# A change to a kernel

A Trainium2 kernel in raw Bass. Each change is traced through the code before it is run; then its result is given, and at the end why.

## The inputs

From the reference program:

~~~python
D_MODEL = 1024
BATCH = 1
SEQ = 256
DEPTH = 2
MIX_WIDTH = D_MODEL
HEAD_DIM = 64
ATTN_WIDTH = D_MODEL // 2
N_Q_HEADS = ATTN_WIDTH // HEAD_DIM
N_KV_HEADS = N_Q_HEADS // 4
KV_WIDTH = N_KV_HEADS * HEAD_DIM
WINDOW = 128
BLOCK = 128
ROPE_THETA = 500000.0
ROPE_DIM = HEAD_DIM // 4
CONV_WIDTH = D_MODEL // 4
CONV_K = 3
POOL_WIDTH = D_MODEL // 4
POOL_WINDOWS = (2, 4, 8, 16)
POOL_GROUP = POOL_WIDTH // len(POOL_WINDOWS)
IN_WIDTH = ATTN_WIDTH + 2 * KV_WIDTH + 3 * CONV_WIDTH + POOL_WIDTH
IN_SPLITS = (ATTN_WIDTH,
             ATTN_WIDTH + KV_WIDTH,
             ATTN_WIDTH + 2 * KV_WIDTH,
             ATTN_WIDTH + 2 * KV_WIDTH + CONV_WIDTH,
             ATTN_WIDTH + 2 * KV_WIDTH + 2 * CONV_WIDTH,
             ATTN_WIDTH + 2 * KV_WIDTH + 3 * CONV_WIDTH)
PEER_HEADS = 8
PEER_NKEYS = 128
PEER_EXPERTS = PEER_NKEYS * PEER_NKEYS
PEER_QDIM = 256
PEER_TOPK = 16
PEER_CHUNK = 128
EPS = 1e-6
MASK_VALUE = -1e30
DEPTH_2 = 1
MIX_WIDTH_2 = D_MODEL
def setup_inputs(seed=0):
    out = dict(first_inputs(seed))
    for name, value in second_inputs(seed + 1).items():
        if name != "x":
            out[name + "_2"] = value
    return out
def setup_inputs(seed=0):
    import zlib
    import numpy as np
    out = dict(_drawn_inputs(seed))
    spreads = {}
    factors = {'norm1_g': 3.465,
     'norm2_g': 3.67,
     'q_norm_g': 8.0,
     'k_norm_g': 8.0,
     'attn_sink': 8.0,
     'mix_norm_w_2': 2.824,
     's5_lambda_re_2': 64.0,
     's5_lambda_im_2': 37.752,
     's5_log_dt_2': 38.032,
     's5_b_re_2': 52.384,
     's5_b_im_2': 52.056,
     's5_c_re_2': 54.224,
     's5_c_im_2': 52.008,
     'ssd_conv_b_2': 6.32,
     'ssd_d_2': 168.807,
     'ssd_norm_w_2': 4.289,
     'xa_norm_w_2': 8.0,
     'mem_norm_w_2': 8.0,
     'ffn_norm_w_2': 4.759,
     'ffn_conv_b_2': 33.946,
     'final_norm_w_2': 21.977}
    for name, (base, spread) in spreads.items():
        noise = np.random.default_rng([zlib.crc32(name.encode()), seed]).standard_normal(out[name].shape)
        drawn = base * np.exp(spread * noise) if base else spread * noise
        out[name] = __import__('jax').numpy.asarray(drawn.astype(out[name].dtype))
    for name, factor in factors.items():
        out[name] = (out[name] * factor).astype(out[name].dtype)
    return out
~~~

## The kernel

This version passes the check below. Parts that the changes do not touch are left out, as marked.

~~~python
import math
from contextlib import ExitStack
import concourse.bass as bass
from concourse import mybir
ALU = mybir.AluOpType
ACT = mybir.ActivationFunctionType
F32 = mybir.dt.float32
F32R = mybir.dt.float32r
I32 = mybir.dt.int32
U32 = mybir.dt.uint32
AX_X = mybir.AxisListType.X
P = 128
T = 256
TT = T // P
D = 1024
KD = D // P
DEPTH = 2
EPS = 1e-6
NEG = -1e30
SLOTS = 8
HIGHS = 4
U_PARAMS, N_PARAMS = 0, 2
U_ADA, N_ADA = 2, 16
U_IN, N_IN = 18, 14
U_ADB, N_ADB = 32, 32
U_OUT, N_OUT = 64, 8
U_WQ, N_WQ = 72, 16
U_EXP, N_EXP = 88, 256
PER_LAYER = U_EXP + N_EXP
# ... lines 30 to 39 left out
L_N1, L_N2, L_BADA, L_QG, L_KG, L_CONV, L_PSC, L_SINK = 0, 8, 16, 64, 65, 66, 72, 74
L_COLS = 90
# ... lines 42 to 47 left out
W_CW, W_CB, W_SN, W_SD, W_UD = _cols(56), _cols(14), _cols(6), _cols(6), _cols(2)
W_FW, W_FB = _cols(66), _cols(22)
W_LR, W_LI, W_DT = _cols(8), _cols(8), _cols(8)
W_DTB, W_ALOG = _cols(12), _cols(12)
W_COLS = _at
_at = 0
C_ID, C_ONE, C_BLK, C_ROT, C_TRI, C_CAUS = (_cols(128) for _ in range(6))
# ... lines 55 to 60 stand in the diff
    if i < 2 * AHEAD:
        return i if i < 2 else 2 * i - 2 - i % 2
    if i < 4 * AHEAD - 2:
        return 4 * ((i - 2 * AHEAD) // 2) + 4 + i % 2
    return i
def layer_stream(layer):
    first = layer * PER_LAYER
    parts = [("params", U_PARAMS, N_PARAMS), ("ada", U_ADA, N_ADA), ("in", U_IN, N_IN),
             ("adb", U_ADB, N_ADB - HOISTED), ("out", U_OUT, N_OUT), ("wq", U_WQ, N_WQ)]
# ... lines 70 to 77 stand in the diff
def hoisted_units(layer):
    own = [(layer * PER_LAYER + U_ADB + i, 16 + i) for i in range(N_ADB - HOISTED, N_ADB)]
    after = (layer + 1) * PER_LAYER
    rest = [(after + U_ADA + i, i) for i in range(N_ADA)] + [(after + U_ADB + i, 16 + i) for i in range(N_ADB - HOISTED)]
    return own + rest if layer + 1 < DEPTH else own
PLACES = [layer_stream(layer) for layer in range(DEPTH)]
STREAM = [u for units, _ in PLACES for u in units] + list(range(BASE2, UNITS))
STARTS = [sum(len(units) for units, _ in PLACES[:n]) for n in range(DEPTH + 1)]
# ... lines 86 to 88 left out
    def mark(self, ins, name):
        self.n[name] = self.n.get(name, 0) + 1
        ins.then_inc(self.sems(name), 1)
# ... lines 92 to 94 left out
    def wait(self, name, value):
        self.eng.wait_ge(self.sems(name), value)
def program(nc, wstream, consts, mixconst, crow, xT, memT, pos, vec2, s5b, s5c, wglu, wdt, out):
    ctx = ExitStack()
    with ctx:
        def sb(name, shape, dt=F32):
            return ctx.enter_context(nc.sbuf_tensor(name, shape, dt))
        def two(name, shape):
            at = -(-nc.sbuf_base // 32) * 32
# ... lines 104 to 107 left out
        def rounded(at, *shape):
            return nc.alloc_sbuf_tensor_at(f"part_at_{at}", [P, *shape], F32R, offset=arena_at + 4 * at)[:, :, :]
        RING, RING_LO = two("ring", [P, SLOTS, D])
        H, H_LO = two("normed", [P, KD, T])
        WK, WK_LO = two("work", [P, 2, D])
        HOT = nc.alloc_sbuf_tensor_at("one_hots", [P, HIGHS, D], F32, offset=-(-nc.sbuf_base // 32) * 32)
        RING_HI = sb("ring_hi", [P, HIGHS, D], F32R)
        H32 = WK[:, :, :].rearrange("p a (k t) -> p (a k) t", t=T)
        STAGE = HOT[:, HIGHS - 1, :].rearrange("p (s c) -> p s c", s=2)
        H_HI = sb("normed_hi", [P, KD, T], F32R)
        X = sb("residual", [P, KD, T])
        CST = sb("consts_sb", [P, C_COLS])
        LV = sb("layer_vectors", [P, L_COLS])
        PK = sb("pool_and_keys", [P, 512])
        MOD = sb("modulation", [P, 48])
# ... lines 123 to 128 stand in the diff
        CROW_KEPT = nc.dram_tensor("c_row_kept", (P, D), F32, kind="Internal").ap()
        RAW = [PK[:, 0:512], RS[:, 0:2, :].rearrange("p a t -> p (a t)"), J[:, 0:2, :].rearrange("p a t -> p (a t)")]
        loaded = [ctx.enter_context(nc.semaphore(f"loaded{i}")) for i in range(SLOTS)]
        units_used = ctx.enter_context(nc.semaphore("units_used"))
        pool_of = [ctx.enter_context(nc.semaphore(f"stage{i}")) for i in range(120)]
        named = {}
        def S(name):
            if name not in named:
                named[name] = pool_of[len(named)]
            return named[name]
# ... lines 139 to 144 left out
        def col(t, c):
            return t[:, c:c + 1]
        ident = CST[:, C_ID:C_ID + P]
        ones = CST[:, C_ONE:C_ONE + P]
        blk64 = CST[:, C_BLK:C_BLK + P]
        rot = CST[:, C_ROT:C_ROT + P]
# ... lines 151 to 155 left out
        class Arena:
# ... lines 157 to 172 left out
            def split(self, *shape):
# ... lines 174 to 177 left out
        def stream(sp, base, u0, u1):
            for n in range(base + u0, base + u1):
                sp.wait_ge(units_used, n - (SLOTS - 1))
                sp.dma_start(RING[:, n % SLOTS, :], wstream[STREAM[n]]).then_inc(loaded[n % SLOTS], 16)
        def arrived(eng, base, u):
            eng.wait_ge(loaded[u % SLOTS], base * (16 // SLOTS) + 16 * (u // SLOTS + 1))
        def used(base, u):
            return base + (u + 1)
        class Tiles:
            def __init__(self):
                self.n = 0
            def bank(self, pe):
                return self.bank_after(pe, "bank_emptied")
            def bank_after(self, pe, emptied):
                if self.n >= 4:
                    pe.wait_ge(S(emptied), self.n - 3)
                self.n += 1
                return 2 + (self.n - 1) % 4
            def linear(self, pe, base, u0, n, hi, lo, s0):
                for i in range(n):
                    b = self.bank(pe)
                    pe.wait_ge(S("split"), s0 + i + 1)
                    unit_product(pe, PS[:, b, 0:T], u0 + i, hi, lo).then_inc(units_used, 1)
        def parts_of(u):
            return RING_HI[:, u % HIGHS, :], RING_LO[:, u % SLOTS, :]
        def unit_product(pe, dst, u, hi, lo):
            w_hi, w_lo = parts_of(u)
            for k in range(KD):
                o = slice(k * P, (k + 1) * P)
                pe.matmul(dst, w_hi[:, o], hi[:, k, :], start=(k == 0), stop=False)
                pe.matmul(dst, w_hi[:, o], lo[:, k, :], start=False, stop=False)
                mm = pe.matmul(dst, w_lo[:, o], hi[:, k, :], start=False, stop=(k == KD - 1))
            return mm
# ... lines 211 to 219 left out
        def split_high(act, base, u, fresh):
            arrived(act.eng, base, u)
            if not fresh:
                act.eng.wait_ge(units_used, base + (u - HIGHS + 1))
# ... lines 224 to 228 left out
        def operand_high(act, hi, full, n, ready, name):
            for k in range(n):
                act.wait(ready, k + 1)
# ... lines 232 to 236 left out
        class Drain:
            def __init__(self, eng):
                self.eng, self.n = eng, 0
            def __call__(self):
                self.n += 1
                return 2 + (self.n - 1) % 4
        def norm_squares(act, src, sq, name):
            act(nc.scalar.activation(sq, src, ACT.Square), name + "_squares")
        def norm_sum(pe, sq, n, name, bank=1):
# ... lines 246 to 249 left out
        def norm_inverse(v, width, name, bank=1):
# ... lines 251 to 284 left out
        with nc.Block() as block:
            @block.sync
            def _(sp):
                sp.dma_start(CST[:, :], consts).then_inc(S("inputs"), 16)
                sp.dma_start(X[:, :, :], xT).then_inc(S("inputs"), 16)
                sp.dma_start(posi, pos).then_inc(S("inputs"), 16)
                for u in range(SLOTS):
                    sp.dma_start(RING[:, u, :], wstream[STREAM[u]]).then_inc(loaded[u], 16)
# ... lines 293 to 298 stand in the diff
                reduce_angle(v, red, ang, tmp)
                quarter_turn(v, red2, red, tmp)
            @block.scalar
            def _(sc):
                act = Steps(sc, S)
                act.wait("angle", 10)
                act(sc.activation(COSSIN[:, 0, :], red2, ACT.Sin), "tables")
                act(sc.activation(COSSIN[:, 1, :], red, ACT.Sin), "tables")
        end_of_block()
        at = {}
        for layer in range(DEPTH):
            base = STARTS[layer]
            place = PLACES[layer][1]
            S_ADA, S_IN, S_ADB, S_OUT, S_WQ, S_EXP = (place[n] for n in ("ada", "in", "adb", "out", "wq", "exp"))
            S_END = S_EXP + N_EXP
            a = Arena()
            CROW = a(D)
            MASK = a(512)
# ... lines 317 to 323 stand in the diff
            VP = a(2, 2, P)
            CU = a(2, T + 2)
            CY = a(2, T)
# ... lines 327 to 343 stand in the diff
                def _(pool):
                    pool.memset(VP, 0.0).then_inc(S("cleared"), 1)
                    pool.memset(CU, 0.0).then_inc(S("cleared"), 1)
                    pool.memset(PU, 0.0).then_inc(S("cleared"), 1)
                @block.tensor
                def _(pe):
# ... lines 350 to 408 stand in the diff
                    arrived(sc, base, 0)
                    sc.activation(LV[:, :], RING[:, 0, 0:L_COLS], ACT.Copy).then_inc(units_used, 1)
                    arrived(sc, base, 1)
                    sc.activation(PK[:, :], RING[:, 1, 0:512], ACT.Copy).then_inc(units_used, 1)
                    norm_squares(act, X[:, :, :], SQ, "n1")
                    norm_root(act, "n1")
                    if layer == 0:
                        act.wait("c_row", 16)
                        act(sc.activation(CROW, CROW, ACT.Silu), "c_act")
# ... lines 418 to 447 stand in the diff
                def _(dve):
                    v = Steps(dve, S)
                    dve.wait_ge(units_used, base + N_PARAMS)
# ... lines 451 to 469 stand in the diff
                    for i in range(HIGHS):
# ... lines 471 to 517 stand in the diff
                        v(dve.tensor_scalar(CY[:, i, :], CU[:, i, 0:T], w[0], None, ALU.mult), "conv")
# ... lines 519 to 525 stand in the diff
                        hi = T + 16 - lo
                        v(dve.tensor_tensor(dst[:, :, lo:hi], src[:, :, lo - m:hi - m], src[:, :, lo + n:hi + n],
                                            ALU.add), "pool")
                    for g, src in enumerate((P2, P4, P8, P16)):
# ... lines 530 to 575 stand in the diff
            Q = a(16, T)
            KS = a(32, P)
            V16 = a(32, 16)
            I16 = a(32, 16, dt=U32)
# ... lines 580 to 594 left out
            with nc.Block() as block:
                @block.sync
                def _(sp):
                    stream(sp, base, S_WQ + SLOTS, S_EXP)
                    def spill(p):
                        sp.wait_ge(S("ahead_gelu"), p + 1)
                        sp.dma_start(SPILL[layer, p], STAGE[:, p % 2, :]).then_inc(S(f"spilled{p % 2}"), 16)
# ... lines 602 to 606 left out
                    for q in range(2):
                        sp.wait_ge(S(f"spilled{q}"), 16 * (AHEAD // 2))
                @block.tensor
                def _(pe):
# ... lines 611 to 613 left out
                    def keys(h):
# ... lines 615 to 617 left out
                        for m in range(4):
                            tt, half = m // 2, m % 2
# ... lines 620 to 622 left out
                    for h in range(8):
                        for i in (2 * h, 2 * h + 1):
                            b = tiles.bank_after(pe, "q_copied")
                            pe.wait_ge(S("split"), i + 1)
                            unit_product(pe, PS[:, b, 0:T], S_WQ + i, H_HI, H_LO).then_inc(units_used, 1)
# ... lines 628 to 631 left out
                    def ahead():
                        for p in range(AHEAD):
                            if p >= 2:
                                pe.wait_ge(S("ahead_gelu"), p - 1)
                            for e in range(2):
                                u = S_EXP + 2 * p + e
                                arrived(pe, base, u)
                                for k in range(KD):
# ... lines 640 to 642 left out
                                    if k == KD - 1:
                                        mm.then_inc(units_used, 1)
                                    yield
                    first = ahead()
# ... lines 647 to 667 left out
                def _(sc):
# ... lines 669 to 674 left out
                    nxt = Drain(sc)
# ... lines 676 to 679 left out
                    for i in range(N_WQ):
                        sc.wait_ge(units_used, used(base, S_WQ + i))
# ... lines 682 to 688 left out
                    def ahead_gelu(p):
                        sc.wait_ge(units_used, used(base, S_EXP + 2 * p + 1))
# ... lines 691 to 792 left out
            with nc.Block() as block:
# ... lines 794 to 799 left out
                def _(sp):
                    def reload(p):
                        if p >= 3:
                            sp.wait_ge(S("weighted"), p - 2)
# ... lines 804 to 894 left out
                def _(dve):
                    def low(i, r):
                        dve.wait_ge(S("high"), r * SLOTS + (i + 1 - V0))
                        dve.tensor_tensor(RING_LO[:, i % SLOTS, :], RING[:, i % SLOTS, :],
                                          RING_HI[:, i % HIGHS, :].bitcast(F32), ALU.subtract).then_inc(S("split"), 1)
# ... lines 900 to 966 left out
        base = STARTS[DEPTH]
# ... lines 968 to 977 left out
        there, a.at = a.at, here
        SYQ = a(6, T)
        mix_at = a.at
        MIX = a(8, T)
        a.at = max(a.at, there)
# ... lines 983 to 988 left out
        there, a.at = a.at, here
        SQ = a(KD, T)
        a.at = there
# ... lines 992 to 1005 left out
        MIX_LO = rounded(mix_at, 8, T)
        with nc.Block() as block:
# ... lines 1008 to 1079 left out
                pe.wait_ge(S("bank_emptied"), tiles.n)
# ... lines 1081 to 1105 left out
            def _(sc):
# ... lines 1107 to 1121 left out
                nxt = Drain(sc)
# ... lines 1123 to 1144 left out
                for i in range(14):
                    act.wait("convolved", i + 1)
                    act.mark(sc.activation(XC[:, i, :], XC[:, i, :], ACT.Silu,
                                           bias=V2[:, W_CB + i:W_CB + i + 1]), "xbc")
# ... lines 1149 to 1165 left out
            def _(dve):
# ... lines 1167 to 1242 left out
                nxt = Drain(dve)
# ... lines 1244 to 1275 left out
                v(dve.tensor_copy(LAST, PS[:, b, 24:48].rearrange("p (a b) -> p a b", a=2)), "bank_emptied")
# ... lines 1277 to 1301 left out
                    v(dve.tensor_copy(CB[:, g, :], PS[:, nxt(), 0:384]), "bank_emptied")
# ... lines 1303 to 1341 left out
                v.mark(dve.tensor_copy(MIX_HI2[:, 2:8, :], MIX[:, 2:8, :]), "mix_low")
# ... lines 1343 to 1357 left out
                    v.mark(dve.tensor_tensor(X[:, i, :], PS[:, nxt(), 0:T], X[:, i, :], ALU.add), "bank_emptied")
# ... lines 1359 to 1361 left out
        a.at = keep
        MEM = a(8, T)
        MN, MN_LO, MN_HI = a.split(8, T)
        SQ, SQ2 = a(8, T), a(8, T)
# ... lines 1366 to 1369 left out
        MX, NMX, SUM = a(8), a(8), a(8)
        PTX = a(4, 2, T)
        with nc.Block() as block:
# ... lines 1373 to 1425 left out
            def _(sc):
# ... lines 1427 to 1436 left out
                nxt = Drain(sc)
# ... lines 1438 to 1448 left out
                for h in range(4):
                    act.wait("maxed", h + 1)
                    for qt in range(TT):
                        i = 2 * h + qt
                        act.mark(sc.activation(EX[:, i, :], PS[:, h % 2, qt * T:(qt + 1) * T], ACT.Exp,
                                               bias=NMX[:, i:i + 1], scale=1.0 / 16, accum_out=SUM[:, i:i + 1]), "exps")
# ... lines 1455 to 1460 left out
            def _(dve):
# ... lines 1462 to 1483 left out
                nxt = Drain(dve)
# ... lines 1485 to 1488 left out
                    v(dve.tensor_copy(PTX[:, h, :, :].rearrange("p a b -> p (a b)"), PS[:, nxt(), :]), "bank_emptied")
                for c in range(8):
                    v.wait("attended", c + 1)
                    v(dve.tensor_copy(OX[:, c, :], PS[:, nxt(), 0:T]), "bank_emptied")
# ... lines 1493 to 1497 left out
                    v.mark(dve.tensor_tensor(X[:, i, :], PS[:, nxt(), 0:T], X[:, i, :], ALU.add), "bank_emptied")
# ... lines 1499 to 1501 left out
        a.at = keep
        SQ = a(KD, T)
# ... lines 1504 to 1506 left out
        with nc.Block() as block:
# ... lines 1508 to 1543 left out
            def _(sc):
# ... lines 1545 to 1551 left out
                for f in range(N_FF):
# ... lines 1553 to 1557 left out
                    act(sc.activation(CV[:, f % 2, :], CV[:, f % 2, :], ACT.Silu,
                                      bias=V2[:, W_FB + f:W_FB + f + 1]), "silu")
# ... lines 1560 to 1622 left out
    for qt in range(TT):
# ... lines 1624 to 1634 left out
def kernel(**inputs):
# ... lines 1636 to 1647 left out
    for l in range(DEPTH):
# ... lines 1649 to 1653 left out
        pv[:, L_QG] = np.tile(g["q_norm_g"][l], 2)
# ... lines 1655 to 1664 left out
        ada = g["w_ada"][l].T.reshape(N_ADA + N_ADB, P, D)
# ... lines 1666 to 1699 left out
    for at, name in ((W_MIX, "mix_norm_w_2"), (W_XA, "xa_norm_w_2"), (W_MEM, "mem_norm_w_2"),
                     (W_FFN, "ffn_norm_w_2"), (W_SN, "ssd_norm_w_2"), (W_CB, "ssd_conv_b_2"),
                     (W_UD, "s5_d_2"), (W_FB, "ffn_conv_b_2")):
# ... lines 1703 to 1739 left out
~~~

## The check

Each version is built for the chip and then run in the instruction-level simulator with its race detector on. The run must end, and the outputs must be finite and agree with the reference within bounds. A version can fail by a data race, a semaphore race, a deadlock, NaN or inf, wrong values, a read of memory that it has not written, or a refusal by the build. The simulator fills memory that was never written with NaN and refuses most reads of bytes that still belong to an earlier tile.

## Change 1, to the kernel above

~~~diff
--- before.py
+++ after.py
@@ -55,6 +55,7 @@
 C_IOTA, C_I16, C_INV = _cols(128), _cols(16), _cols(1)
 C_COLS = _at
 C_MASK, C_CNT = 0, 512
+IN_ORDER = (4, 0, 1, 2, 3) + tuple(range(5, N_IN))
 HOISTED = 8
 HOIST_AT = 14
 def expert_unit(i):
@@ -70,8 +71,9 @@
     units, place = [], {}
     for name, u, n in parts:
         place[name] = len(units)
-        if layer == 0 or name not in ("ada", "adb"):
-            units += range(first + u, first + u + n)
+        order = IN_ORDER if name == "in" else range(n)
+        if name != "adb" and (layer == 0 or name != "ada"):
+            units += [first + u + i for i in order]
     place["exp"] = len(units)
     units += [first + U_EXP + expert_unit(i) for i in range(N_EXP)]
     return units, place
@@ -123,6 +125,7 @@
         S1G = sb("scale_gain", [P, 16])
         RS = sb("rstd", [P, 3, T])
         COSSIN = sb("rope", [P, 2, T])
+        EPS_COL = sb("eps", [P, 1])[:, :]
         J = sb("routes", [P, 3, T])
         PS = ctx.enter_context(nc.psum_tensor("banks", [P, 8, 512], F32))
         SPILL = nc.dram_tensor("spill", (DEPTH, AHEAD, P, 512), F32, kind="Internal").ap()
@@ -293,6 +296,7 @@
             @block.vector
             def _(dve):
                 v = Steps(dve, S)
+                v.mark(dve.memset(EPS_COL, EPS), "eps")
                 v.wait("inputs", 48)
                 v(dve.tensor_copy(posf, posi), "pos")
                 v(dve.tensor_scalar(ang, posf, invf, None, ALU.mult), "pos")
@@ -317,7 +321,8 @@
             INV_CNT = a(2, T)
             Z = a(14, T)
             SQ = a(KD, T)
-            QSQ, QVAR, QN, QR, QT = (a(5, T) for _ in range(5))
+            QSQ, QSTD, QN, QR = (a(5, T) for _ in range(4))
+            QT = a(2, T)
             SC = a(16, T)
             MX, NMX, ESK, SUM = a(16), a(16), a(16), a(16)
             PT = a(8, 2, T)
@@ -327,17 +332,36 @@
             PU, P2, P4, P8, P16 = (a(2, T + 16) for _ in range(5))
             PL = a(2, T)
             MIX, MIX_LO, MIX_HI = a.split(8, T)
+            late = a(D)
+            ADB = [SQ[:, 0:4, :].rearrange("p a b -> p (a b)"), SQ[:, 4:8, :].rearrange("p a b -> p (a b)"), late]
+            N_LATE = N_ADB - HOISTED if layer == 0 else 0
             with nc.Block() as block:
                 @block.sync
                 def _(sp):
                     if layer == 0:
                         sp.dma_start(CROW, crow).then_inc(S("c_row"), 16)
                     sp.dma_start(AR[:, D:2 * D], mixconst).then_inc(S("mix_consts"), 16)
+                    def late_unit(k):
+                        if k < N_LATE:
+                            if k >= 3:
+                                sp.wait_ge(S("modulated"), k - 2)
+                            sp.dma_start(ADB[k % 3], wstream[layer * PER_LAYER + U_ADB + k])\
+                                .then_inc(S(f"late{k % 3}"), 16)
                     if layer == 0:
                         stream(sp, base, SLOTS, S_IN)
                         sp.wait_ge(S("c_act"), 1)
                         sp.dma_start(CROW_KEPT, CROW).then_inc(S("c_row_kept"), 16)
-                    stream(sp, base, max(SLOTS, S_IN if layer == 0 else 0), S_WQ + SLOTS)
+                    stream(sp, base, max(SLOTS, S_IN if layer == 0 else 0), S_OUT + 4)
+                    sp.wait_ge(S("n1_sum"), 1)
+                    for k in range(3):
+                        late_unit(k)
+                    stream(sp, base, S_OUT + 4, S_OUT + 8)
+                    for k in range(3, 8):
+                        late_unit(k)
+                    for i in range(N_OUT):
+                        stream(sp, base, S_WQ + i, S_WQ + i + 1)
+                        late_unit(8 + 2 * i)
+                        late_unit(9 + 2 * i)
                     if layer == 0:
                         sp.wait_ge(S("c_row_kept"), 16)
                 @block.gpsimd
@@ -350,59 +374,100 @@
                     pe.wait_ge(units_used, base + N_PARAMS)
                     norm_sum(pe, SQ, KD, "n1")
                     pe.wait_ge(S("h_low"), KD)
-                    tiles = Tiles()
-                    tiles.linear(pe, base, S_IN, N_IN, H_HI, H_LO, 0)
-                    pe.wait_ge(S("qk_squares"), 1)
-                    for i in range(5):
-                        b = tiles.bank(pe)
-                        pe.matmul(PS[:, b, 0:T], blk64, QSQ[:, i, :], start=True, stop=True)\
+                    def unit(i):
+                        if i >= 4:
+                            pe.wait_ge(S("z_copied"), i - 3)
+                        pe.wait_ge(S("split"), i + 1)
+                        unit_product(pe, PS[:, 2 + i % 4, 0:T], S_IN + i, H_HI, H_LO).then_inc(units_used, 1)
+                    def qk_sum(i):
+                        pe.wait_ge(S("qk_squares"), i + 1)
+                        if i >= 2:
+                            pe.wait_ge(S("qk_std"), i - 1)
+                        pe.matmul(PS[:, 6, (i % 2) * T:(i % 2 + 1) * T], blk64, QSQ[:, i, :], start=True, stop=True)\
                             .then_inc(S("qk_sums"), 1)
-                    pe.wait_ge(S("qk_normed"), 2)
-                    for i in range(5):
-                        b = tiles.bank(pe)
-                        pe.matmul(PS[:, b, 0:T], rot, QN[:, i, :], start=True, stop=True)\
+                    def rotate(i):
+                        pe.wait_ge(S("qk_normed"), i + 1)
+                        if i >= 2:
+                            pe.wait_ge(S("rot_taken"), i - 1)
+                        pe.matmul(PS[:, 7, (i % 2) * T:(i % 2 + 1) * T], rot, QN[:, i, :], start=True, stop=True)\
                             .then_inc(S("qk_rotated"), 1)
-                    b = tiles.bank(pe)
-                    for kt in range(TT):
-                        mm = pe.transpose(PS[:, b, kt * P:(kt + 1) * P], Z[:, 5, kt * P:(kt + 1) * P], ident)
-                    mm.then_inc(S("v_turned"), 1)
-                    pe.wait_ge(S("qk_roped"), 1)
-                    for hh in range(8):
+                    def turn_values():
+                        pe.wait_ge(S("z_copied"), 6)
+                        for kt in range(TT):
+                            mm = pe.transpose(PS[:, 1, kt * P:(kt + 1) * P], Z[:, 5, kt * P:(kt + 1) * P], ident)
+                        mm.then_inc(S("v_turned"), 1)
+                    def score(hh):
                         j, half = hh // 2, hh % 2
                         rows = slice(64 * half, 64 * half + 64)
-                        b = tiles.bank(pe)
+                        pe.wait_ge(S("qk_roped"), j + 2)
+                        if hh == 1:
+                            pe.wait_ge(S("v_padded"), 2)
+                        if hh >= 2:
+                            pe.wait_ge(S("score_taken"), hh - 1)
                         for qt in range(TT):
-                            mm = pe.matmul(PS[:, b, qt * T:(qt + 1) * T], QR[rows, j, qt * P:(qt + 1) * P],
-                                           QR[rows, 4, :], start=True, stop=True)
+                            mm = pe.matmul(PS[:, hh % 2, qt * T:(qt + 1) * T], QR[rows, j + 1, qt * P:(qt + 1) * P],
+                                           QR[rows, 0, :], start=True, stop=True)
                         mm.then_inc(S("scored"), 1)
-                    pe.wait_ge(S("pooled"), 1)
-                    for i in range(2):
-                        b = tiles.bank(pe)
-                        pe.matmul(PS[:, b, 0:T], PK[:, i * P:(i + 1) * P], PL[:, i, :], start=True, stop=True)\
-                            .then_inc(S("pool_mixed"), 1)
-                    at["pool"] = tiles.n
-                    pe.wait_ge(S("probs"), 1)
-                    for hh in range(8):
-                        b = tiles.bank(pe)
+                    unit(0)
+                    for i in range(5):
+                        unit(i + 1)
+                        qk_sum(i)
+                    unit(6)
+                    turn_values()
+                    rotate(0)
+                    for i in range(1, 5):
+                        unit(6 + i)
+                        rotate(i)
+                    for i in range(3):
+                        unit(11 + i)
+                        score(2 * i)
+                        score(2 * i + 1)
+                    score(6)
+                    score(7)
+                    def turn_probs(hh):
+                        pe.wait_ge(S("probs"), hh // 4 + 1)
+                        if hh < 4:
+                            pe.wait_ge(S("z_copied"), N_IN)
+                        else:
+                            pe.wait_ge(S("probs_taken"), hh - 3)
                         for kt in range(TT):
                             for qt in range(TT):
-                                mm = pe.transpose(PS[:, b, kt * T + qt * P:kt * T + (qt + 1) * P],
+                                mm = pe.transpose(PS[:, 2 + hh % 4, kt * T + qt * P:kt * T + (qt + 1) * P],
                                                   SC[:, 2 * hh + qt, kt * P:(kt + 1) * P], ident)
                         mm.then_inc(S("probs_turned"), 1)
-                    at["attended"] = tiles.n
-                    pe.wait_ge(S("v_padded"), 1)
-                    pe.wait_ge(S("bank_emptied"), tiles.n)
-                    for j in range(4):
-                        b = tiles.bank(pe)
+                    def attend(j):
+                        pe.wait_ge(S("probs_taken"), 2 * j + 2)
+                        if j < 2:
+                            pe.wait_ge(S("score_taken"), 8)
+                        else:
+                            pe.wait_ge(S("mix_low"), j - 1)
                         for n in range(4):
                             half, kt = n // 2, n % 2
-                            mm = pe.matmul(PS[:, b, 0:T], VP[:, kt, half, :], PT[:, 2 * j + half, kt, :],
+                            mm = pe.matmul(PS[:, j % 2, 0:T], VP[:, kt, half, :], PT[:, 2 * j + half, kt, :],
                                            start=(n == 0), stop=(n == 3))
                         mm.then_inc(S("attended"), 1)
-                    pe.wait_ge(S("conv_mixed"), 2)
-                    pe.wait_ge(S("bank_emptied"), tiles.n)
-                    pe.wait_ge(S("mix_low"), 5)
-                    tiles.linear(pe, base, S_OUT, N_OUT, MIX_HI, MIX_LO, N_IN)
+                    for hh in range(4):
+                        turn_probs(hh)
+                    pe.wait_ge(S("pooled"), 1)
+                    pe.wait_ge(S("qk_std"), 5)
+                    pe.wait_ge(S("rot_taken"), 5)
+                    for i in range(2):
+                        pe.matmul(PS[:, 6 + i, 0:T], PK[:, i * P:(i + 1) * P], PL[:, i, :], start=True, stop=True)\
+                            .then_inc(S("pool_mixed"), 1)
+                    attend(0)
+                    attend(1)
+                    for hh in range(4, 8):
+                        turn_probs(hh)
+                    attend(2)
+                    attend(3)
+                    pe.wait_ge(S("mix_low"), 8)
+                    for i in range(N_OUT):
+                        if i < 4:
+                            pe.wait_ge(S("probs_taken"), 5 + i)
+                        else:
+                            pe.wait_ge(S("x_mixed"), i - 3)
+                        pe.wait_ge(S("split"), N_IN + i + 1)
+                        unit_product(pe, PS[:, 2 + i % 4, 0:T], S_OUT + i, MIX_HI, MIX_LO).then_inc(units_used, 1)
                 @block.scalar
                 def _(sc):
                     act = Steps(sc, S)
@@ -418,30 +483,56 @@
                     for i in range(HIGHS):
                         split_high(act, base, S_IN + i, True)
                     operand_high(act, H_HI, H, KD, "n1_applied", "h_high")
-                    nxt = Drain(sc)
+                    def standard(i):
+                        act.wait("qk_sums", i + 1)
+                        act.mark(sc.activation(QSTD[:, i, :], PS[:, 6, (i % 2) * T:(i % 2 + 1) * T], ACT.Sqrt,
+                                               bias=EPS_COL, scale=1.0 / 64), "qk_std")
                     for i in range(N_IN):
                         sc.wait_ge(units_used, used(base, S_IN + i))
-                        b = nxt()
-                        act.mark(sc.activation(Z[:, i, :], PS[:, b, 0:T], ACT.Copy), "bank_emptied")
+                        if i < 5:
+                            act.mark(sc.activation(QSQ[:, i, :], PS[:, 2 + i % 4, 0:T], ACT.Square), "qk_squares")
+                        act.mark(sc.activation(Z[:, i, :], PS[:, 2 + i % 4, 0:T], ACT.Copy), "z_copied")
                         if i + HIGHS < N_IN:
                             split_high(act, base, S_IN + i + HIGHS, False)
-                    act.wait("bank_emptied", N_IN)
-                    act(sc.activation(QSQ, Z[:, 0:5, :], ACT.Square), "qk_squares")
-                    act.wait("qk_inverse", 1)
-                    act(sc.activation(QVAR, QVAR, ACT.Sqrt), "qk_rstd")
-                    act.wait("maxes", 2)
-                    act(sc.activation(ESK, ESK, ACT.Exp), "sink_exp")
-                    for i in range(16):
-                        act.mark(sc.activation(SC[:, i, :], SC[:, i, :], ACT.Exp, bias=NMX[:, i:i + 1],
-                                               accum_out=SUM[:, i:i + 1]), "exps")
+                        if 2 <= i < 7:
+                            standard(i - 2)
+                        if i == 7:
+                            act.wait("v_turned", 1)
+                            act.wait("cleared", 3)
+                            vt = PS[:, 1, 0:T].rearrange("p (k h d) -> p k h d", k=2, h=2)
+                            act.mark(sc.activation(VP[:, :, 0, 0:64], vt[:, :, 0, :], ACT.Copy), "v_padded")
+                            act.mark(sc.activation(VP[:, :, 1, 64:128], vt[:, :, 1, :], ACT.Copy), "v_padded")
+                    def exponentials(g):
+                        act.wait("maxes", 2 * g + 2)
+                        act.mark(sc.activation(ESK[:, 8 * g:8 * g + 8], ESK[:, 8 * g:8 * g + 8], ACT.Exp), "sink_exp")
+                        for i in range(8 * g, 8 * g + 8):
+                            act.mark(sc.activation(SC[:, i, :], SC[:, i, :], ACT.Exp, bias=NMX[:, i:i + 1],
+                                                   accum_out=SUM[:, i:i + 1]), "exps")
+                    exponentials(0)
+                    exponentials(1)
                     for i in range(HIGHS):
                         split_high(act, base, S_OUT + i, False)
+                    def probs_copy(hh):
+                        act.wait("probs_turned", hh + 1)
+                        act.mark(sc.activation(PT[:, hh, :, :].rearrange("p a b -> p (a b)"), PS[:, 2 + hh % 4, :],
+                                               ACT.Copy), "probs_taken")
+                    def attended_high(j):
+                        act.wait("attended", j + 1)
+                        act.mark(sc.activation(MIX_HI[:, j, :], PS[:, j % 2, 0:T], ACT.Copy), "mix_high")
+                    for hh in range(4):
+                        probs_copy(hh)
                     act.wait("conv_mixed", 2)
-                    act.wait("bank_emptied", at["pool"])
-                    act.mark(sc.activation(MIX_HI[:, 4:8, :], MIX[:, 4:8, :], ACT.Copy), "mix_high")
-                    for j in range(4):
-                        act.wait("bank_emptied", at["attended"] + j + 1)
-                        act.mark(sc.activation(MIX_HI[:, j, :], MIX[:, j, :], ACT.Copy), "mix_high")
+                    act.mark(sc.activation(MIX_HI[:, 4:6, :], MIX[:, 4:6, :], ACT.Copy), "side_high")
+                    for i in range(2):
+                        act.wait("pool_mixed", i + 1)
+                        act.mark(sc.activation(MIX_HI[:, 6 + i, :], PS[:, 6 + i, 0:T], ACT.Copy,
+                                               scale=LV[:, L_PSC + i:L_PSC + i + 1]), "side_high")
+                    attended_high(0)
+                    attended_high(1)
+                    for hh in range(4, 8):
+                        probs_copy(hh)
+                    attended_high(2)
+                    attended_high(3)
                     for i in range(HIGHS, N_OUT):
                         split_high(act, base, S_OUT + i, False)
                 @block.vector
@@ -451,19 +542,18 @@
                     norm_inverse(v, D, "n1")
                     if layer == 0:
                         v.wait("c_act", 1)
-                    def modulation(u0, n, c):
-                        for i in range(n if layer == 0 else 0):
-                            u = u0 + i
+                        for i in range(N_ADA):
+                            u = S_ADA + i
                             arrived(dve, base, u)
                             dve.tensor_tensor_reduce(RING[:, u % SLOTS, :], RING[:, u % SLOTS, :], CROW, 1.0, 0.0,
-                                                     ALU.mult, ALU.add, MOD[:, c + i:c + i + 1])\
-                                .then_inc(units_used, 1)
-                    modulation(S_ADA, N_ADA, 0)
-                    ready = 16
-                    if layer == 0:
+                                                     ALU.mult, ALU.add, MOD[:, i:i + 1]).then_inc(units_used, 1)
                         dve.wait_ge(units_used, used(base, S_ADA + N_ADA - 1))
-                    else:
-                        ready = 40
+                    def modulation(k0, k1):
+                        for k in range(k0, min(k1, N_LATE)):
+                            dve.wait_ge(S(f"late{k % 3}"), 16 * (k // 3 + 1))
+                            v.mark(dve.tensor_tensor_reduce(ADB[k % 3], ADB[k % 3], CROW, 1.0, 0.0, ALU.mult, ALU.add,
+                                                            MOD[:, 16 + k:17 + k]), "modulated")
+                    ready = 16 if layer == 0 else 40
                     v(dve.tensor_tensor(MOD[:, 0:ready], MOD[:, 0:ready], LV[:, L_BADA:L_BADA + ready], ALU.add), "mod")
                     v(dve.tensor_scalar(S1G[:, 0:8], MOD[:, 8:16], 1.0, None, ALU.add), "mod")
                     v(dve.tensor_tensor(S1G[:, 0:8], S1G[:, 0:8], LV[:, L_N1:L_N1 + 8], ALU.mult), "mod")
@@ -471,47 +561,68 @@
                         split_low(v, S_IN + i, i)
                     norm_apply(v, H[:, :, :], X[:, :, :], S1G[:, 0:8], MOD[:, 0:8], "n1")
                     operand_low(v, H_LO, H, H_HI, KD, "h_high", "h_low")
-                    for i in range(HIGHS, N_IN):
+                    def low(i):
                         split_low(v, S_IN + i, i)
-                    dve.wait_ge(units_used, used(base, S_IN + N_IN - 1))
-                    modulation(S_ADB, 3, 16)
-                    nxt = Drain(dve)
-                    nxt.n = N_IN
-                    v.n["bank_emptied"] = N_IN
-                    for i in range(5):
-                        v.wait("qk_sums", i + 1)
-                        v(dve.tensor_scalar(QVAR[:, i, :], PS[:, nxt(), 0:T], 1.0 / 64, EPS, ALU.mult, ALU.add),
-                          "bank_emptied")
-                    v(dve.reciprocal(QVAR, QVAR), "qk_inverse")
-                    modulation(S_ADB + 3, 2, 19)
-                    v.wait("qk_rstd", 1)
-                    v(dve.scalar_tensor_tensor(QN[:, 0:4, :], Z[:, 0:4, :], LV[:, L_QG:L_QG + 1], QVAR[:, 0:4, :],
-                                               ALU.mult, ALU.mult), "qk_normed")
-                    v(dve.scalar_tensor_tensor(QN[:, 4, :], Z[:, 4, :], LV[:, L_KG:L_KG + 1], QVAR[:, 4, :],
-                                               ALU.mult, ALU.mult), "qk_normed")
-                    v(dve.tensor_tensor(QR, QN, COSSIN[:, 0:1, :].to_broadcast([P, 5, T]), ALU.mult), "qk_cos")
-                    modulation(S_ADB + 5, 1, 21)
-                    for i in range(5):
+                    def qk_norm(i):
+                        gain = L_KG if i == 0 else L_QG
+                        v.wait("qk_std", i + 1)
+                        v(dve.reciprocal(QSTD[:, i, :], QSTD[:, i, :]), "qk_inverse")
+                        v(dve.scalar_tensor_tensor(QN[:, i, :], Z[:, i, :], LV[:, gain:gain + 1], QSTD[:, i, :],
+                                                   ALU.mult, ALU.mult), "qk_normed")
+                        v.mark(dve.tensor_tensor(QR[:, i, :], QN[:, i, :], COSSIN[:, 0, :], ALU.mult), "qk_cos")
+                    def qk_rope(i):
                         v.wait("qk_rotated", i + 1)
-                        v(dve.tensor_tensor(QT[:, i, :], PS[:, nxt(), 0:T], COSSIN[:, 1, :], ALU.mult),
-                          "bank_emptied")
-                    v(dve.tensor_tensor(QR, QR, QT, ALU.add), "qk_roped")
-                    v.wait("v_turned", 1)
-                    v.wait("cleared", 3)
-                    b = nxt()
-                    vt = PS[:, b, 0:T].rearrange("p (k h d) -> p k h d", k=2, h=2)
-                    v(dve.tensor_copy(VP[:, :, 0, 0:64], vt[:, :, 0, :]), "v_padded")
-                    v(dve.tensor_copy(VP[:, :, 1, 64:128], vt[:, :, 1, :]), "bank_emptied")
-                    v.wait("mix_consts", 16)
-                    modulation(S_ADB + 6, 2, 22)
-                    for hh in range(8):
+                        v(dve.tensor_tensor(QT[:, i % 2, :], PS[:, 7, (i % 2) * T:(i % 2 + 1) * T], COSSIN[:, 1, :],
+                                            ALU.mult), "rot_taken")
+                        v.wait("qk_cos", i + 1)
+                        v.mark(dve.tensor_tensor(QR[:, i, :], QR[:, i, :], QT[:, i % 2, :], ALU.add), "qk_roped")
+                    def take_score(hh):
                         v.wait("scored", hh + 1)
                         v(dve.scalar_tensor_tensor(SC[:, 2 * hh:2 * hh + 2, :].rearrange("p a b -> p (a b)"),
-                                                   PS[:, nxt(), :], 0.125, MASK, ALU.mult, ALU.add), "bank_emptied")
-                    v(dve.tensor_reduce(MX, SC, AX_X, ALU.max), "max")
-                    v(dve.tensor_tensor(MX, MX, LV[:, L_SINK:L_SINK + 16], ALU.max), "max")
-                    v(dve.tensor_scalar(NMX, MX, -1.0, None, ALU.mult), "maxes")
-                    v(dve.tensor_tensor(ESK, LV[:, L_SINK:L_SINK + 16], MX, ALU.subtract), "maxes")
+                                                   PS[:, hh % 2, :], 0.125, MASK, ALU.mult, ALU.add), "score_taken")
+                        v.mark(dve.tensor_reduce(MX[:, 2 * hh:2 * hh + 2], SC[:, 2 * hh:2 * hh + 2, :], AX_X, ALU.max),
+                               "max")
+                    def maxes(g):
+                        o, s = slice(8 * g, 8 * g + 8), slice(L_SINK + 8 * g, L_SINK + 8 * g + 8)
+                        v.wait("max", 9 * g + 4)
+                        v(dve.tensor_tensor(MX[:, o], MX[:, o], LV[:, s], ALU.max), "max")
+                        v.mark(dve.tensor_scalar(NMX[:, o], MX[:, o], -1.0, None, ALU.mult), "maxes")
+                        v.mark(dve.tensor_tensor(ESK[:, o], LV[:, s], MX[:, o], ALU.subtract), "maxes")
+                        v.n["max"] += 4
+                    def probabilities(g):
+                        o = slice(8 * g, 8 * g + 8)
+                        v.wait("exps", 8 * g + 8)
+                        v.wait("sink_exp", g + 1)
+                        v(dve.tensor_tensor(SUM[:, o], SUM[:, o], ESK[:, o], ALU.add), "soft")
+                        v(dve.reciprocal(SUM[:, o], SUM[:, o]), "soft")
+                        v.mark(dve.tensor_tensor(SC[:, o, :], SC[:, o, :], SUM[:, o].unsqueeze(2).to_broadcast([P, 8, T]),
+                                                 ALU.mult), "probs")
+                    low(4)
+                    low(5)
+                    low(6)
+                    qk_norm(0)
+                    low(7)
+                    qk_norm(1)
+                    low(8)
+                    qk_norm(2)
+                    low(9)
+                    low(10)
+                    qk_norm(3)
+                    low(11)
+                    qk_rope(0)
+                    low(12)
+                    qk_norm(4)
+                    qk_rope(1)
+                    low(13)
+                    qk_rope(2)
+                    qk_rope(3)
+                    qk_rope(4)
+                    v.wait("mix_consts", 16)
+                    for hh in range(4):
+                        take_score(hh)
+                    maxes(0)
+                    v.wait("cleared", 3)
+                    v.wait("z_copied", 12)
                     v(dve.tensor_tensor(CU[:, :, 1:T + 1], Z[:, 10:12, :], Z[:, 6:8, :], ALU.mult), "conv")
                     for i in range(2):
                         w = [LV[:, L_CONV + 2 * n + i:L_CONV + 2 * n + i + 1] for n in range(3)]
@@ -519,7 +630,12 @@
                         for n in (1, 2):
                             v(dve.scalar_tensor_tensor(CY[:, i, :], CU[:, i, n:n + T], w[n], CY[:, i, :],
                                                        ALU.mult, ALU.add), "conv")
-                        v(dve.tensor_tensor(MIX[:, 4 + i, :], CY[:, i, :], Z[:, 8 + i, :], ALU.mult), "conv_mixed")
+                        v.mark(dve.tensor_tensor(MIX[:, 4 + i, :], CY[:, i, :], Z[:, 8 + i, :], ALU.mult), "conv_mixed")
+                    for hh in range(4, 8):
+                        take_score(hh)
+                    maxes(1)
+                    probabilities(0)
+                    v.wait("z_copied", 14)
                     v(dve.tensor_copy(PU[:, :, 8:8 + T], Z[:, 12:14, :]), "pool")
                     for dst, src, lo, m, n in ((P2, PU, 1, 1, 0), (P4, P2, 2, 1, 1), (P8, P4, 4, 2, 2),
                                                (P16, P8, 8, 4, 4)):
@@ -530,46 +646,39 @@
                         r = slice(64 * (g % 2), 64 * (g % 2) + 64)
                         v(dve.tensor_tensor(PL[r, g // 2, :], src[r, g // 2, 8:8 + T], INV_CNT[r, g // 2, :],
                                             ALU.mult), "pool")
-                    v(dve.tensor_tensor(PL, PL, Z[:, 12:14, :], ALU.subtract), "pooled")
-                    for i in range(2):
-                        v.wait("pool_mixed", i + 1)
-                        v(dve.tensor_scalar(MIX[:, 6 + i, :], PS[:, nxt(), 0:T], LV[:, L_PSC + i:L_PSC + i + 1],
-                                            None, ALU.mult), "bank_emptied")
-                    modulation(S_ADB + 8, 16, 24)
-                    v.wait("exps", 16)
-                    v.wait("sink_exp", 1)
-                    v(dve.tensor_tensor(SUM, SUM, ESK, ALU.add), "soft")
-                    v(dve.reciprocal(SUM, SUM), "soft")
-                    v(dve.tensor_tensor(SC, SC, SUM.unsqueeze(2).to_broadcast([P, 16, T]), ALU.mult), "probs")
-                    for hh in range(8):
-                        v.wait("probs_turned", hh + 1)
-                        v(dve.tensor_copy(PT[:, hh, :, :].rearrange("p a b -> p (a b)"), PS[:, nxt(), :]),
-                          "bank_emptied")
-                    if layer == 0:
-                        dve.wait_ge(units_used, used(base, S_ADB + N_ADB - HOISTED - 1))
-                        v(dve.tensor_tensor(MOD[:, 16:40], MOD[:, 16:40], LV[:, L_BADA + 16:L_BADA + 40], ALU.add),
-                          "mod")
-                    v(dve.tensor_scalar(S1G[:, 8:16], MOD[:, 32:40], 1.0, None, ALU.add), "mod")
-                    v(dve.tensor_tensor(S1G[:, 8:16], S1G[:, 8:16], LV[:, L_N2:L_N2 + 8], ALU.mult), "mod")
+                    v.mark(dve.tensor_tensor(PL, PL, Z[:, 12:14, :], ALU.subtract), "pooled")
+                    probabilities(1)
                     for i in range(HIGHS):
                         split_low(v, S_OUT + i, N_IN + i)
+                    modulation(0, 8)
+                    v.wait("side_high", 1)
+                    v.mark(dve.tensor_tensor(MIX_LO[:, 4:6, :], MIX[:, 4:6, :], MIX_HI[:, 4:6, :].bitcast(F32),
+                                             ALU.subtract), "side_low")
+                    for i in range(2):
+                        v.wait("side_high", i + 2)
+                        v.mark(dve.scalar_tensor_tensor(MIX_LO[:, 6 + i, :], PS[:, 6 + i, 0:T],
+                                                        LV[:, L_PSC + i:L_PSC + i + 1], MIX_HI[:, 6 + i, :].bitcast(F32),
+                                                        ALU.mult, ALU.subtract), "side_low")
                     for j in range(4):
-                        v.wait("attended", j + 1)
-                        v(dve.tensor_copy(MIX[:, j, :], PS[:, nxt(), 0:T]), "bank_emptied")
-                    v.wait("mix_high", 1)
-                    v.mark(dve.tensor_tensor(MIX_LO[:, 4:8, :], MIX[:, 4:8, :], MIX_HI[:, 4:8, :].bitcast(F32),
-                                             ALU.subtract), "mix_low")
-                    for j in range(4):
-                        v.wait("mix_high", j + 2)
-                        v.mark(dve.tensor_tensor(MIX_LO[:, j, :], MIX[:, j, :], MIX_HI[:, j, :].bitcast(F32),
+                        v.wait("mix_high", j + 1)
+                        v.mark(dve.tensor_tensor(MIX_LO[:, j, :], PS[:, j % 2, 0:T], MIX_HI[:, j, :].bitcast(F32),
                                                  ALU.subtract), "mix_low")
+                    if layer == 0:
+                        v.wait("modulated", 8)
+                        v(dve.tensor_tensor(MOD[:, 16:24], MOD[:, 16:24], LV[:, L_BADA + 16:L_BADA + 24], ALU.add), "mod")
                     for i in range(N_OUT):
                         if i + HIGHS < N_OUT:
                             split_low(v, S_OUT + i + HIGHS, N_IN + i + HIGHS)
                         dve.wait_ge(units_used, used(base, S_OUT + i))
-                        v.mark(dve.scalar_tensor_tensor(X[:, i, :], PS[:, nxt(), 0:T], col(MOD[:, 16:24], i),
-                                                        X[:, i, :], ALU.mult, ALU.add), "bank_emptied")
-                    v.wait("bank_emptied", nxt.n)
+                        v.mark(dve.scalar_tensor_tensor(X[:, i, :], PS[:, 2 + i % 4, 0:T], col(MOD[:, 16:24], i),
+                                                        X[:, i, :], ALU.mult, ALU.add), "x_mixed")
+                        modulation(8 + 2 * i, 10 + 2 * i)
+                    if layer == 0:
+                        v.wait("modulated", N_LATE)
+                        v(dve.tensor_tensor(MOD[:, 24:40], MOD[:, 24:40], LV[:, L_BADA + 24:L_BADA + 40], ALU.add), "mod")
+                    v(dve.tensor_scalar(S1G[:, 8:16], MOD[:, 32:40], 1.0, None, ALU.add), "mod")
+                    v(dve.tensor_tensor(S1G[:, 8:16], S1G[:, 8:16], LV[:, L_N2:L_N2 + 8], ALU.mult), "mod")
+                    v.wait("x_mixed", N_OUT)
             end_of_block()
             a = Arena()
             SQ = a(KD, T)
~~~

### Trace

1. Hunks in order.
 - `IN_ORDER` puts weight unit 4 first in the "in" part. `layer_stream` drops "adb" in every layer and "ada" in layer 1.
 - `EPS_COL` is a new [P,1] column, set by a DVE memset counted on "eps".
 - `QVAR` becomes `QSTD`, `QT` shrinks to 2 tiles, and `late` plus the `ADB` views of SQ are added, with `N_LATE`.
 - SP: late units arrive on "late0..2", gated by "modulated" and "n1_sum". The ring stream is cut into pieces.
 - PE: fixed banks. Banks 2-5 serve products and turned probabilities, 6 the qk sums, 7 the rotations, 0/1 scores and attention, 1 the turned values.
 - ACT: "z_copied", "qk_squares", "qk_std", "v_padded", "sink_exp", "exps", "probs_taken", "side_high", "mix_high".
 - DVE: `qk_norm`, `qk_rope`, `take_score`, `maxes`, `probabilities`, side lows, "x_mixed", "modulated".

2. Does dropping adb break slot arithmetic? `arrived` uses `base * (16 // SLOTS)`, so base must be a multiple of 8. Layer 0 has 2+16+14+8+16+256 = 312 = 39*8. Layer 1 has 2+14+8+16+256 = 296 = 37*8, so `STARTS` is 0, 312, 608. In layer 0 S_IN=18, S_OUT=32, S_WQ=40, S_EXP=56. The SP pieces run 8..18, 18..36, 36..40, then 40..48 one by one, and the next block starts at `S_WQ + SLOTS` = 48. No unit is skipped.

3. Unit order: Z[0] is now K and Z[1..4] are Q. `gain = L_KG if i == 0 else L_QG` agrees, as does the score's `QR[rows, j + 1, ...]` against `QR[rows, 0, :]`. V remains Z[5]. The conv tiles 6..11 and pool tiles 12, 13 are unmoved. This closes.

4. Late units: each ADB view holds 4*256 = 1024 elements, one unit. For k=3 SP waits "modulated" >= 1, the reader of slot 0. At k=23 it waits 21, the count after unit 20, again the same slot. DVE waits `16 * (k // 3 + 1)`: 16 for k=0, 128 for k=23. SP issues k=8+2i and 9+2i after ring unit S_WQ+i, which needs units_used of 33+i. That count is reached when PE finishes output unit i, before DVE modulates those two. No cycle appears. "n1_sum" comes from `norm_sum`, whose body is left out, so its exact count is not judged here.

5. Space: the arena loses 3*256 and gains 1024 floats, 1 KiB net. Its capacity is in omitted lines, so the total cannot be formed.

6. Product banks 2-5: PE unit 4 waits "z_copied" >= 1. ACT issues Square before Copy on the same bank, and the Trainium skill (PSUM page) describes ScalarE's queue as strict FIFO. The Square of unit i thus precedes the counted Copy. The handoff to `turn_probs(0..3)` is `S("z_copied"), N_IN`, and for hh=4 it is "probs_taken" >= 1. Output unit 0 waits "probs_taken" 5, the reader of bank 2 at hh=4. This closes.

7. Bank 6 is split into halves. Can PE write one half while ACT reads the other? `qk_sum(1)` waits "qk_squares" >= 2 and has no qk_std wait. It writes columns 256..511, while `standard(0)` reads 0..255 after "qk_sums" >= 1. Nothing orders that pair. The Trainium skill (PSUM page) says a PE write and a ScalarE read of one bank and quadrant at once collide even on disjoint columns. By timing, `qk_sum(1)` directly follows unit 2 on PE, while ACT reaches `standard(0)` only after unit 2's Square, Copy and a 1024-wide split. Actual overlap is therefore possible rather than certain. Bank 7 has the same shape with `rotate(1)` and DVE's `qk_rope(0)`. This is an open, schedule-dependent hazard.

8. QK chain waits: ACT at i=2..6 runs standard(0..4), and PE issues qk_sum(i) directly after unit i+1. `rotate(0)` needs "qk_normed" 1, from `qk_norm(0)` after low(6). low(6) needs the high part of unit 6, whose split comes at ACT i=2, before standard(0). low(13) sits after qk_rope(1), which needs rotate(1), issued after unit 7. PE can reach that without unit 13. No cycle.

9. Scores: score(0) needs "qk_roped" 2, and score(1) waits "v_padded" 2, which frees bank 1. score(2) waits "score_taken" 1. DVE takes 0..3 and PE can run score(4) after score_taken 3 and unit 13. low(13) is already issued before the takes. This also proceeds.

10. The "max" counter, followed by hand. `mark` adds 1 to `n[name]` and does `ins.then_inc(self.sems(name), 1)`. `wait` is `self.eng.wait_ge(self.sems(name), value)`. Takes 0..3 each mark one `tensor_reduce`, so semaphore = 4 and n = 4. `maxes(0)` waits `9 * g + 4` = 4, which passes. Its `v(..., "max")` brings semaphore and n to 5. `v.n["max"] += 4` then makes n = 9 in Python only, with no instruction issued.

11. Takes 4..7 add four marks: semaphore 9, n = 13. `maxes(1)` emits `v.wait("max", 13)`. Could anything supply the other four? ACT and PE print no increment of "max", and the only other increment by DVE is the `tensor_tensor` after this very wait. That would give 10, still below 13.

12. Could the omitted `__call__` add more than one? The old code did two `v(...)` calls on "maxes" and ACT waited `maxes` 2. The five rope calls on "rot_taken" are likewise matched by waits up to 5. One increment per call is the scheme, and the software count n would have been right without the added 4. The wait at 13 is unsatisfiable on every schedule.

13. Consequences: DVE stops before `probabilities(0)`, so "probs" never reaches 1. PE stops in `turn_probs(0)`. ACT stops in `exponentials(1)` at "maxes" 4. SP stops on units_used for later units. The block never ends, already in layer 0.

14. Remaining places: `probabilities(g)` waits 8g+8 "exps" and g+1 "sink_exp", matching the ACT marks. `attend(2)` waits "mix_low" 1, the DVE reader of bank 0, which itself waits "mix_high" 1, so both readers are done. The side tiles 6 and 7 wait "pool_mixed" through "side_high". "mix_low" reaches only 4 in the DVE loop, `for j in range(4)`, with the side tiles counted on "side_low". PE waits `S("mix_low"), 8`. That is a second wait nothing can meet: four increments against eight.

15. Weighing: two unsatisfiable waits stand, "max" 13 against 9 and later "mix_low" 8 against 4, both independent of timing. The shared-half banks 6 and 7 are met earlier but need a real overlap or a detector that counts whole banks. The forecast is a hang in the first layer's mix block, at the second group's maximum.

Verdict before the run: it deadlocks (chance of passing: 3 in 100).

### Result

The version failed with a data race.

~~~text
PsumBankConflict: PSUM bank conflict (core 0): Activation READ(banks) and the earlier PE WRITE(banks) both use PSUM bank 6, partitions 0-31, and nothing orders them: the earlier instruction is PE instruction #82 and engine Activation is only synchronized with PE instructions through #81.
Prior Instruction I-360 :  PE Matmult wait:S[stage13]>=2 out=[dt.float32@banks_set+3328:[[4096, 128], [1, 256]]] in=[dt.float32@arena_set+7936:[[32768, 128], [1, 256]], dt.float32@consts_sb_set+256:[[913, 128], [1, 128]]] start_tensor_calc=True stop_tensor_calc=True tile_size=(128, 128) tile_position=(0, 0)  update:S[stage14]++1
Current Instruction I-1045 : ACT Activation wait:S[stage14]>=1 out=[dt.float32@arena_set+8960:[[32768, 128], [1, 256]]] in=[dt.float32@banks_set+3072:[[4096, 128], [1, 256]], dt.float32@eps_set:[[1, 128], [1, 1]], 0.015625, 0] func=ActivationFunctionType.Sqrt  update:S[stage15]++1
~~~

## Trying a fix

Step 7 found this: PE #82 is `qk_sum(1)` (stage13>=2, offset 3328), the Activation `standard(0)` (stage14>=1, offset 3072). Each write needs the previous half's read finished. Bank 7 is mended alike; so are the counts of steps 11 and 14.

~~~diff
--- before.py
+++ after.py
@@ -382,12 +382,12 @@
                     def qk_sum(i):
                         pe.wait_ge(S("qk_squares"), i + 1)
-                        if i >= 2:
-                            pe.wait_ge(S("qk_std"), i - 1)
+                        if i >= 1:
+                            pe.wait_ge(S("qk_std"), i)
                         pe.matmul(PS[:, 6, (i % 2) * T:(i % 2 + 1) * T], blk64, QSQ[:, i, :], start=True, stop=True)\
                             .then_inc(S("qk_sums"), 1)
                     def rotate(i):
                         pe.wait_ge(S("qk_normed"), i + 1)
-                        if i >= 2:
-                            pe.wait_ge(S("rot_taken"), i - 1)
+                        if i >= 1:
+                            pe.wait_ge(S("rot_taken"), i)
                         pe.matmul(PS[:, 7, (i % 2) * T:(i % 2 + 1) * T], rot, QN[:, i, :], start=True, stop=True)\
                             .then_inc(S("qk_rotated"), 1)
@@ -461,5 +461,6 @@
                     attend(2)
                     attend(3)
-                    pe.wait_ge(S("mix_low"), 8)
+                    pe.wait_ge(S("mix_low"), 4)
+                    pe.wait_ge(S("side_low"), 3)
                     for i in range(N_OUT):
                         if i < 4:
@@ -585,9 +586,8 @@
                     def maxes(g):
                         o, s = slice(8 * g, 8 * g + 8), slice(L_SINK + 8 * g, L_SINK + 8 * g + 8)
-                        v.wait("max", 9 * g + 4)
+                        v.wait("max", 5 * g + 4)
                         v(dve.tensor_tensor(MX[:, o], MX[:, o], LV[:, s], ALU.max), "max")
                         v.mark(dve.tensor_scalar(NMX[:, o], MX[:, o], -1.0, None, ALU.mult), "maxes")
                         v.mark(dve.tensor_tensor(ESK[:, o], LV[:, s], MX[:, o], ALU.subtract), "maxes")
-                        v.n["max"] += 4
                     def probabilities(g):
                         o = slice(8 * g, 8 * g + 8)
~~~

Banks 6 and 7 now alternate strictly between PE and their reader. No cycle follows: `standard(i-1)` needs only unit i+1, issued before `qk_sum(i)`; `qk_rope(0)` follows `low(11)`, which needs unit 7, issued before `rotate(1)`. The "max" waits become 4 and 9, matching the marks, and PE waits for four "mix_low" and three "side_low". What remains uncertain lies in left-out helpers: the "n1_sum" count, arena aliases and the step counter. Chance of passing: 80 in 100.

The patched version passed the check.

The pass confirms that the patched orders and counts let every block end; no hunk was tested alone, and the patched version was not run on a chip. The patch cures the fault and gives up PE writing one half while the other is read. The forecast's "needs only unit i+1" is false: `standard(i-1)` also waits for `qk_sums` >= i, which `qk_sum(i-1)` supplies. That `low(11)` waits for the high part rests on left-out lines.

## Why change 1 failed

The deciding rule is bank × quadrant, not bytes, as the Trainium skill's PSUM page has it. Before the change `Tiles.bank` gave successive sums and rotations different banks of 2 to 5, and reused one only after `bank_emptied`.

A chip is exposed too: the same page gives error 1004 and wrong reads when such accesses overlap, even on disjoint columns. Whether this pair overlaps in time was not run.

The trace in hindsight. Step 7 found the exact pair and the rule, then left it as "an open, schedule-dependent hazard". Step 15 ranked it below the hangs because they were "independent of timing" and this needed "a real overlap or a detector that counts whole banks". It assumed, without checking, that a missing order might go unreported. The waits in step 7 already showed that no order exists, and the check runs with its race detector on. `standard(0)` also executes well before `maxes(1)`, so the earlier fault should have led.

The hang of steps 10 to 12 is supported by the code: `v.wait("max", 13)` against 4 + 1 + 4 = 9 increments, where the 1 rests on the `v(...)` call, whose body is left out. Step 13 names the wrong wait for SP in that hang: in layer 0 the ring stream up to `S_OUT + 8` needs `units_used` of at most 32, which input unit 13 supplies, and SP would then stop in `late_unit(3)` on `modulated` >= 1, because `modulation(0, 8)` stands after `maxes(1)` on DVE. Step 14's second one is supported too: `mix_low` >= 8 against 4. Neither was run to. The patched version has neither: it waits for `5 * g + 4` = 9 with the added 4 gone, and for `mix_low` >= 4 plus `side_low` >= 3 (1 + 2 marks).

To carry over. When a change packs two double-buffered results into column halves of one PSUM bank on the same quadrants, check that each engine's accesses to one half are ordered with every other engine's accesses to the other half. An unordered pair met early outranks a certain hang further on when a race detector is running.
